# A change to a kernel

A Trainium2 kernel in raw Bass. Each change is traced through the code before it is run; then its result is given, and at the end why.

## The inputs

From the reference program:

~~~python
D_MODEL = 1024
BATCH = 1
SEQ = 128
DEPTH = 2
DEC_BATCH = 1
DEC_SEQ = 1024
PAST_LEN = 128
GRID_W = 64
N_BRANCH = 3
NA_HEADS = 8
NA_HEAD_DIM = 64
NA_WIDTH = NA_HEADS * NA_HEAD_DIM
NA_WIN_ROWS = 8
NA_WIN_COLS = 16
FNET_GROUPS = 4
FNET_GROUP_DIM = 128
FNET_WIDTH = FNET_GROUPS * FNET_GROUP_DIM
DIFF_HEADS = 4
DIFF_QK_DIM = 64
DIFF_V_DIM = 2 * DIFF_QK_DIM
DIFF_WIDTH = DIFF_HEADS * DIFF_V_DIM
BRANCH_WIDTH = 512
IN_WIDTH = 4 * NA_WIDTH + 2 * FNET_WIDTH + 4 * DIFF_WIDTH + N_BRANCH * D_MODEL
ROPE_BASE = 10000.0
EPS = 1e-6
Q_BLOCK = 128
NEG_INF = -1e30
kernel_name = "hybrid_diffusion_na_fnet_diffattn_step"
F32 = jnp.float32
_drawn_inputs = setup_inputs
def setup_inputs(seed: int = 0) -> dict:
    key = jax.random.key(seed)
    ks = jax.random.split(key, 24)
    n = jax.random.normal
    D = D_MODEL
    return {
        "x_prompt": n(ks[0], (BATCH, SEQ, D), F32),
        "x_sample": n(ks[1], (DEC_BATCH, DEC_SEQ, D), F32),
        "cache_na_k": n(ks[2], (DEC_BATCH, DEPTH, NA_HEADS, PAST_LEN, NA_HEAD_DIM), F32),
        "cache_na_v": n(ks[3], (DEC_BATCH, DEPTH, NA_HEADS, PAST_LEN, NA_HEAD_DIM), F32),
        "cache_diff_k": n(ks[4], (DEC_BATCH, DEPTH, DIFF_HEADS, PAST_LEN, 2 * DIFF_QK_DIM), F32),
        "cache_diff_v": n(ks[5], (DEC_BATCH, DEPTH, DIFF_HEADS, PAST_LEN, DIFF_V_DIM), F32),
        "c": n(ks[6], (DEC_BATCH, D), F32),
        "c_ctx": n(ks[7], (D,), F32),
        "norm_g": 1.0 + 0.02 * n(ks[8], (DEPTH, D), F32),
        "w_mod": 0.5 * D ** -0.5 * n(ks[9], (DEPTH, D, 3 * D), F32),
        "b_mod": 0.01 * n(ks[10], (DEPTH, 3 * D), F32),
        "w_in": D ** -0.5 * n(ks[11], (DEPTH, D, IN_WIDTH), F32),
        "na_rpb": 0.1 * n(ks[12], (DEPTH, NA_HEADS, 2 * NA_WIN_ROWS - 1, 2 * NA_WIN_COLS - 1), F32),
        "fnet_w": FNET_WIDTH ** -0.5 * n(ks[13], (DEPTH, FNET_WIDTH, FNET_WIDTH), F32),
        "diff_lq1": 0.1 * n(ks[14], (DEPTH, DIFF_QK_DIM), F32),
        "diff_lk1": 0.1 * n(ks[15], (DEPTH, DIFF_QK_DIM), F32),
        "diff_lq2": 0.1 * n(ks[16], (DEPTH, DIFF_QK_DIM), F32),
        "diff_lk2": 0.1 * n(ks[17], (DEPTH, DIFF_QK_DIM), F32),
        "diff_subln_g": 1.0 + 0.02 * n(ks[18], (DEPTH, DIFF_V_DIM), F32),
        "w_branch": BRANCH_WIDTH ** -0.5 * n(ks[19], (DEPTH, N_BRANCH, BRANCH_WIDTH, D), F32),
        "w_out": D ** -0.5 * n(ks[20], (DEPTH, D, D), F32),
        "final_g": 1.0 + 0.02 * n(ks[21], (D,), F32),
    }
def setup_inputs(seed=0):
    import zlib
    import numpy as np
    out = dict(_drawn_inputs(seed))
    spreads = {}
    factors = {'cache_na_k': 6.031,
     'cache_na_v': 5.075,
     'cache_diff_k': 4.796,
     'cache_diff_v': 4.496,
     'norm_g': 2.93,
     'b_mod': 4.14,
     'na_rpb': 39.32,
     'diff_lq1': 4.379,
     'diff_lk1': 5.297,
     'diff_lq2': 4.386,
     'diff_lk2': 6.101,
     'diff_subln_g': 8.0,
     'final_g': 7.519}
    for name, (base, spread) in spreads.items():
        noise = np.random.default_rng([zlib.crc32(name.encode()), seed]).standard_normal(out[name].shape)
        drawn = base * np.exp(spread * noise) if base else spread * noise
        out[name] = jnp.asarray(drawn.astype(out[name].dtype))
    for name, factor in factors.items():
        out[name] = (out[name] * factor).astype(out[name].dtype)
    return out
~~~

## The kernel

This version passes the check below. Parts that the changes do not touch are left out, as marked.

~~~python
import math
from collections import namedtuple
import numpy as np
import concourse.bass as bass
from concourse import mybir
F32 = mybir.dt.float32
F32R = mybir.dt.float32r
ALU = mybir.AluOpType
ACT = mybir.ActivationFunctionType
AX = mybir.AxisListType
P = 128
DEPTH = 2
D = 1024
KT = D // P
TL = 1024
TC = 128
T = TL + TC
TILES = T // P
LT = TL // P
CH = 384
NC = T // CH
PAST = 128
GW = 64
NA_BATCHES = 4 * LT + 2
WIN = 8
HEADS = 4
# ... lines 27 to 31 left out
FILL = 3
def plan():
    out = [("m", 0, "", i) for i in range(MODS)]
    for l in range(DEPTH):
        for ph in ("na", "fn", "df"):
            if ph == "fn":
                out += [("u", l, ph, g) for g in range(HEADS)]
# ... lines 39 to 45 stand in the diff
            out.append(("b", l, "", i))
            if l + 1 < DEPTH:
# ... lines 48 to 50 left out
STREAM = plan()
CHUNK = {c: i for i, c in enumerate(STREAM)}
SPLIT = [c for c in STREAM if c[0] != "m"]
SPLIT_NO = {c: i for i, c in enumerate(SPLIT)}
JOBS = [c for c in SPLIT if c[0] != "g"]
JOB_NO = {c: i for i, c in enumerate(JOBS)}
# ... lines 57 to 63 left out
def window(t):
    rows = TL // GW
# ... lines 66 to 70 left out
def na_tiles(t):
# ... lines 72 to 74 left out
    nk = n * GW
    tiles = [(P * j, P * j + P, lo // 2 + j) for j in range(4)] + [(nk, nk + PAST, TILES)]
    return tiles + ([(512, nk, lo // 2 + 4)] if nk > 512 else [])
def build(nc, x_prompt, x_sample, cache_na_k, cache_na_v, cache_diff_k, cache_diff_v, cvec, norm_g, w_mod,
# ... lines 79 to 81 left out
    TB = T * 4
# ... lines 83 to 91 left out
    hhi = keep("hhi", [P, KT, T], F32R)
    hlo = keep("hlo", [P, KT, T], F32R)
# ... lines 94 to 113 left out
    TK = T + PAST
# ... lines 115 to 129 left out
    vhi = pl("vhi", [P, TILES + 1, P], F32R)
    vlo = pl("vlo", [P, TILES + 1, P], F32R)
# ... lines 132 to 135 left out
    gst = pl("gst", [P, T])
    zs = pl("zs", [P, T])
    obuf = pl("obuf", [P, T])
    stat = pl("stat", [P, 2, 8])
    na_at = pl.at
    xi = pl("xi", [P, TK])
# ... lines 142 to 148 left out
    vT = pl("vT", [P, T])
# ... lines 150 to 153 left out
    aTh = pl("aTh", [P, LT + 1, 2 * P], F32R)
    aTl = pl("aTl", [P, LT + 1, 2 * P], F32R)
# ... lines 156 to 159 left out
    xi_d = pl("xi_d", [P, TK])
    xh_d = pl("xh_d", [P, TK], F32R)
    xl_d = pl("xl_d", [P, TK], F32R)
    xr = pl("xr", [P, TK])
    xc = pl("xc", [P, TK])
    vT_d = pl("vT_d", [P, T])
    sqo = nc.alloc_sbuf_tensor_at("sqo", [P, T], F32, offset=pl.at)
    rso = nc.alloc_sbuf_tensor_at("rso", [P, T], F32, offset=pl.at + TB)
# ... lines 168 to 204 left out
    ps = nc.alloc_psum_tensor("ps", [P, 8, 512], F32)
    flat = ps[:].rearrange("p b n -> p (b n)")
    def group(g):
        return ps[:, 3 * g:3 * g + NC, 0:CH]
# ... lines 209 to 218 left out
    S = namedtuple("Semaphores", names)(*[nc.alloc_semaphore(n) for n in names])
# ... lines 220 to 227 left out
    def evacuated(*c):
        who = ROUTE[c[0]]
        return evacs[who], sum(ROUTE[x[0]] == who for x in JOBS[:JOB_NO[c] + 1])
# ... lines 231 to 247 left out
    with nc.Block() as block:
        @block.sync
        def _(sp):
            issued = [0]
            def weights_to(n_end):
# ... lines 253 to 280 left out
            def place(n, h, lo, l, ph, p):
                sp.wait_ge(S.x_split, 2 * n + 1)
                for e in range(2):
# ... lines 284 to 297 stand in the diff
                    weights_to(CHUNK["g", l, "", i] + 4)
                    n = l * 3 * KT + i
                    sp.wait_ge(S.fil_evac, 3 * (n + 1))
                    sp.dma_start(gates_dram[i], gst[:]).then_inc(S.g_store, 16)
# ... lines 302 to 306 left out
            sp.dma_start(xtok[:, 0:LT, :], x_sample[0].rearrange("(t p) d -> p t d", p=P)).then_inc(S.xtok_ready, 16)
            sp.dma_start(xtok[:, LT, :], x_prompt[0]).then_inc(S.xtok_ready, 16)
            weights_to(MODS + 2)
            barrier(sp)
            for l in range(DEPTH):
# ... lines 312 to 348 left out
                for m in range(HEADS):
                    weights_to(CHUNK["w", l, "fn", m] + 4)
                    sp.wait_ge(*evacuated("w", l, "fn", m))
# ... lines 352 to 356 left out
                for h in range(HEADS):
                    n, u = 2 * HEADS * l + HEADS + h, l * HEADS + h
                    if h:
                        sp.wait_ge(S.ck_done, n)
                        sp.wait_ge(S.vc_lo, n)
# ... lines 362 to 371 stand in the diff
                    gate_stores(l, "df", h)
                    sp.wait_ge(S.o_store, 16 * n)
                    sp.wait_ge(S.k_store, 32 * (n + 1))
                sp.wait_ge(S.out_ready, (l + 1) * HEADS)
                sp.dma_start(outs_dram[2, HEADS - 1], obuf[:]).then_inc(S.o_store, 16)
# ... lines 377 to 398 left out
                for m in range(KT):
                    weights_to(CHUNK["o", l, "", m] + 3)
                    if m >= 2:
                        sp.wait_ge(*evacuated("o", l, "", m - 2))
# ... lines 403 to 410 left out
            sp.wait_ge(S.fin_st1, 16 * (TILES // 2))
# ... lines 412 to 418 stand in the diff
                    pe.wait_ge(*evacuated(*JOBS[j - 2]))
                for k in range(kt):
                    if rows_ready is not None:
                        pe.wait_ge(rows_ready[0], rows_ready[1] + k + 1)
                    for a, b in ((whi, mhi), (whi, mlo), (wlo, mhi)):
# ... lines 424 to 443 stand in the diff
                return x
            def cached_keys(n):
                pe.wait_ge(S.kv_load, 32 * (n + 1))
                transposed(6, [ck[:]]).then_inc(S.ck_done, 1)
            def new_keys(n, x):
# ... lines 449 to 461 stand in the diff
                return mm(out, q, kkl[:, e, k0:k1], start=False, stop=True)
# ... lines 463 to 481 left out
            for l in range(DEPTH):
# ... lines 483 to 486 left out
                for p in range(HEADS):
                    n, u = 2 * HEADS * l + p, l * HEADS + p
                    u0, b0 = u * 2 * TILES, u * NA_BATCHES
                    if p:
                        pe.wait_ge(S.na_b, u0)
                        pe.wait_ge(S.fil_evac, 3 * (l * 3 * KT + FILL * p))
                    job(("q", l, "na", p), hhi, hlo, (S.h_ready, KT * l) if p == 0 else None)
# ... lines 494 to 503 stand in the diff
                        bank = 3 * e
                        if t == LT:
                            x = score(ps[:, bank, 0:P], e, t, TL + PAST, TK)
                        else:
                            lo, rows, _ = window(t)
                            k0, nk = lo * GW, rows * GW
# ... lines 510 to 514 left out
                    def probs_t(t, e):
                        pe.wait_ge(S.na_p, u0 + 2 * t + e + 1)
                        for k, _, first, count, bank in na_batches(t, e):
                            if k >= 2:
                                pe.wait_ge(S.na_ptc, b0 + k - 1)
                            for j in range(count):
                                c0, c1, _ = na_tiles(t)[first + j]
                                x = nc.tensor.transpose(ps[0:c1 - c0, bank, j * P:(j + 1) * P], sn[:, e, c0:c1], ident[:])
                            x.then_inc(S.na_pt, 1)
                    def values(t):
# ... lines 525 to 527 left out
                        tiles = na_tiles(t)
                        for j, (c0, c1, vtile) in enumerate(tiles):
                            kk = c1 - c0
                            for a, b in ((vhi, pth), (vlo, pth), (vhi, ptl)):
                                x = mm(ps[:, 5, 0:2 * P], a[0:kk, vtile, :], b[0:kk, j], start=(j == 0 and a is vhi and b is pth),
                                       stop=(j == len(tiles) - 1 and b is ptl))
                        x.then_inc(S.na_pv, 1)
                    pe.wait_ge(S.q_placed, 64 * (n + 1))
# ... lines 536 to 541 stand in the diff
                        probs_t(t, 0)
                        if t + 1 < TILES:
# ... lines 544 to 550 stand in the diff
                job(("u", l, "fn", 0), hhi, hlo)
                for g in range(HEADS):
# ... lines 553 to 558 left out
                    pe.wait_ge(*evacuated("u", l, "fn", g))
# ... lines 560 to 585 left out
                def square_sums(n, chunks):
                    pe.wait_ge(S.sqo_ready, n + 1)
                    for c in chunks:
                        if c == 2:
# ... lines 590 to 595 stand in the diff
                    if h:
                        pe.wait_ge(S.df_e, 2 * n9)
# ... lines 598 to 610 stand in the diff
                        if t == LT:
                            x = score(ps[:, 3 * m, 0:P], m, t, TL + PAST, TK)
                        else:
                            for b, (k0, k1) in enumerate(((0, 512), (512, 1024), (1024, 1152))):
                                x = score(ps[:, 3 * m + b, 0:k1 - k0], m, t, k0, k1)
                        x.then_inc(S.df_s, 1)
                    def probs_t(t, g):
                        if g == 0:
                            pe.wait_ge(S.df_p, n9 + t + 1)
                        elif t == LT:
                            return
                        if t or g:
                            pe.wait_ge(S.df_ptc, g0 + 3 * t + g)
                        for j in range(3 if t < LT else 1):
                            kt = 3 * g + j
# ... lines 626 to 664 stand in the diff
                    b = i // KT
                    job(("b", l, "", i), omh[b], oml[b], (S.o_lo, 3 * BK * l + b * BK) if i % KT == 0 else None)
# ... lines 667 to 678 left out
        def _(act):
            fn = nc.scalar.activation
            split = [0]
            def split_to(s_end):
                while split[0] < min(s_end, len(SPLIT)):
                    s = split[0]
                    n, kt = CHUNK[SPLIT[s]], chunk_k(SPLIT[s])
                    act.wait_ge(*loaded_no(n))
                    if s >= 2:
                        act.wait_ge(S.w_used, s - 1)
                    fn(whi[:, s % 2, 0:kt, :], wraw[:, n % 2, 0:kt, :], ACT.Copy).then_inc(S.w_hi, 1)
                    split[0] += 1
# ... lines 691 to 694 left out
            def filled(l, ph, p, i, bank):
                g, n = divmod(i, NC)
                c = ("g", l, "", FILL * (p + (HEADS if ph == "df" else 0)) + g)
                at = l * 3 * KT + c[3]
# ... lines 699 to 714 left out
            def cached_keys(n, outs):
                act.wait_ge(S.ck_done, n + 1)
                for out in outs:
                    x = fn(out[:, TL:TL + PAST], ps[:, 6, 0:P], ACT.Copy)
                x.then_inc(S.ck_used, 1)
            def gate_tanh(l, ph, p):
                g = projected("z", l, ph, p)
                at = l * 3 * KT + FILL * (p + (HEADS if ph == "df" else 0))
# ... lines 723 to 731 stand in the diff
                if n:
                    act.wait_ge(S.k_store, 32 * n)
                fn(kout[:], ps[:, 6, 0:P], ACT.Copy).then_inc(S.kc_used, 1)
                for i, (bank, a, b) in enumerate(((7, 0, 4), (6, 4, 8), (7, 8, 9))):
                    act.wait_ge(S.v_done, 3 * n + i + 1)
                    src = ps[:, bank, 0:(b - a) * P].rearrange("p (t n) -> p t n", n=P)
# ... lines 738 to 744 stand in the diff
                    return
                if m >= 3:
                    act.wait_ge(S.sq_added, (KT - 1) * i + m - 2)
                fn(sq[:, m % 2, :], xT[:, m, :], ACT.Square).then_inc(S.sq_ready, 1)
            act.wait_ge(S.setup_load, 16 * 5)
            fn(cth[:], craw[:], ACT.Tanh, scale=0.5).then_inc(S.cth_ready, 1)
            act.wait_ge(S.lprod_ready, 1)
            fn(lexp[:], lprod[:], ACT.Exp).then_inc(S.cth_ready, 1)
# ... lines 753 to 757 left out
            for l in range(DEPTH):
# ... lines 759 to 768 left out
                for p in range(HEADS):
# ... lines 770 to 774 left out
                    fn(by_chunk(xh[:, 0:T]), g, ACT.Copy, scale=0.125).then_inc(S.act_evac, 1)
                    g = projected("k", l, "na", p)
                    act.wait_ge(S.x_split, 2 * n + 1)
# ... lines 778 to 785 stand in the diff
                        act.wait_ge(S.na_b, u0 + 2 * t + e + 1)
                        fn(sn[:, e, 0:nk], sn[:, e, 0:nk], ACT.Exp, bias=stat[:, e, 2:3],
                           accum_out=stat[:, e, 3:4]).then_inc(S.na_e, 1)
                    def highs(t, e):
                        for k, _, first, count, bank in na_batches(t, e):
                            act.wait_ge(S.na_pt, b0 + k + 1)
                            if e == 0 and first == 0 and t:
                                act.wait_ge(S.na_pv, TILES * u + t)
                            for out, src in na_copies(t, e, first, count, bank, pth):
                                x = fn(out, src, ACT.Copy)
                            x.then_inc(S.na_pth, 1)
# ... lines 797 to 808 left out
                for g in range(HEADS):
# ... lines 810 to 825 left out
                    fn(ft[:, TL:], ps[:, 7, 0:P], ACT.Copy).then_inc(S.f_ctx, 1)
                    act.drain()
                    act.wait_ge(S.q_done, 2 * n + 2)
                    fn(fhi[:, g, :], ft[:], ACT.Copy).then_inc(S.f_hi, 1)
                for m in range(HEADS):
                    g = projected("z", l, "fn", m)
                    if m:
                        act.wait_ge(*evacuated("w", l, "fn", m - 1))
# ... lines 834 to 853 stand in the diff
                    act.wait_ge(S.x_split, 2 * n + 1)
# ... lines 855 to 864 stand in the diff
                        act.wait_ge(S.df_m, 2 * (n9 + t) + m + 1)
                        if t >= 3 and m == 0:
                            act.wait_ge(S.df_pt, g0 + 3 * (t - 2))
                        fn(e[:, t % (3 - m), 0:nk], flat[:, 1536 * m:1536 * m + nk], ACT.Exp,
                           bias=stat[:, t % 2, m:m + 1], accum_out=stat[:, t % 2, 2 + m:3 + m]).then_inc(S.df_e, 1)
                    def highs(t, g):
                        if t == LT and g:
                            return
                        if g == 0 and t % 2 == 0 and t >= 2:
                            act.wait_ge(S.df_pv, u * 5 + t // 2)
                        act.wait_ge(S.df_pt, g0 + 3 * t + g + 1)
                        w = 3 if t < LT else 1
                        fn(aTh[:, 3 * g:3 * g + w, (t % 2) * P:(t % 2 + 1) * P],
# ... lines 878 to 895 stand in the diff
                    act.wait_ge(o_load[i % 2], 16 * (n // 2 + 1))
                    fn(omh[i // BK][:, i % BK, :], oraw[:, i % 2, :], ACT.Copy).then_inc(S.o_hi, 1)
                def y_high(m):
                    act.wait_ge(S.y_added, l * 2 * KT + KT + m + 1)
                    act.wait_ge(S.w_used, SPLIT_NO["b", l, "", 2 * KT - 1] + 1)
                    fn(hhi[:, m, :], ysum[:, m, :], ACT.Copy).then_inc(S.y_hi, 1)
# ... lines 902 to 924 left out
        def _(dve):
# ... lines 926 to 948 left out
            for l in range(DEPTH):
# ... lines 950 to 971 left out
                for m in range(KT):
                    if m + 1 < KT:
                        dve.drain()
                        scaled(m + 1)
                    h_low(m)
                def silu_gate(g, tanh, out):
                    ths[0] += 1
                    dve.wait_ge(S.th_ready, ths[0])
                    v.scalar_tensor_tensor(out=by_chunk(out[:]), in0=by_chunk(tanh[:]), scalar=1.0, in1=g,
                                           op0=ALU.add, op1=ALU.mult).then_inc(S.dve_evac, 1)
                def value_lows(n):
                    for i, (bank, a, b) in enumerate(((7, 0, 4), (6, 4, 8), (7, 8, 9))):
                        dve.wait_ge(S.v_hi, 3 * n + i + 1)
                        src = ps[:, bank, 0:(b - a) * P].rearrange("p (t n) -> p t n", n=P)
                        v.tensor_tensor(vlo[:, a:b, :], src, vhi[:, a:b, :].bitcast(F32), ALU.subtract
                                        ).then_inc(S.v_lo, 1)
# ... lines 988 to 994 stand in the diff
                        c0 = 1536 * e
# ... lines 996 to 998 left out
                        if t == LT:
                            v.tensor_copy(sn[:, e, 0:P], flat[:, c0:c0 + P])
                            v.tensor_reduce(st[:, 0:1], flat[:, c0:c0 + P], AX.X, ALU.max)
                            dve.drain()
                            v.tensor_scalar(st[:, 2:3], st[:, 0:1], -1.0, None, ALU.mult).then_inc(S.na_b, 1)
                            return
                        _, m, at = window(t)
                        nk = m * GW
# ... lines 1007 to 1014 left out
                    def normed(t, e):
                        st = stat[:, e]
                        nk = P if t == LT else window(t)[1] * GW + PAST
                        dve.wait_ge(S.na_e, u0 + 2 * t + e + 1)
                        v.reciprocal(st[:, 4:5], st[:, 3:4])
                        dve.drain()
                        v.tensor_scalar(sn[:, e, 0:nk], sn[:, e, 0:nk], st[:, 4:5], None, ALU.mult
                                        ).then_inc(S.na_p, 1)
                    def lows(t, e):
                        for k, _, first, count, bank in na_batches(t, e):
                            dve.wait_ge(S.na_pth, b0 + k + 1)
                            for (out, src), (hi, _) in zip(na_copies(t, e, first, count, bank, ptl),
                                                           na_copies(t, e, first, count, bank, pth)):
                                x = v.tensor_tensor(out, src, hi.bitcast(F32), ALU.subtract)
                            x.then_inc(S.na_ptc, 1)
                    def gated(t):
# ... lines 1031 to 1033 left out
                        for e in range(2):
                            r = slice(64 * e, 64 * e + 64)
                            x = v.tensor_tensor(obuf[r, P * t:P * t + P], ps[r, 5, P * e:P * e + P],
                                                zs[r, P * t:P * t + P], ALU.mult)
# ... lines 1038 to 1045 stand in the diff
                            gated(t - 1)
                        lows(t, 0)
# ... lines 1048 to 1056 left out
                for g in range(HEADS):
# ... lines 1058 to 1071 left out
                    for i in range(2):
                        bank = 3 * (g % 2) + 2 * i
# ... lines 1074 to 1088 left out
                def head_out(u):
                    dve.wait_ge(S.rso_ready, u + 1)
                    v.scalar_tensor_tensor(out=obuf[:], in0=obuf[:], scalar=subg[:, l:l + 1], in1=rso[:],
                                           op0=ALU.mult, op1=ALU.mult)
                    dve.drain()
                    v.tensor_tensor(obuf[:], obuf[:], zs[:], ALU.mult).then_inc(S.out_ready, 1)
                dve.wait_ge(S.rope_load, 32 * (l + 1))
                for h in range(HEADS):
                    n, u = 2 * HEADS * l + HEADS + h, l * HEADS + h
                    n9 = u * TILES
                    for r in range(2):
                        dve.wait_ge(*evacuated("qk"[r], l, "df", h))
                        v.stream_shuffle(xr[:, 0:TL], xi_d[:, 0:TL], [(i + 16) % 32 for i in range(32)])
                        dve.drain()
                        v.tensor_tensor(xr[:, 0:TL], xr[:, 0:TL], sinT[:], ALU.mult)
# ... lines 1104 to 1119 stand in the diff
                        v.reciprocal(st[:, 4:6], st[:, 2:4])
# ... lines 1121 to 1126 stand in the diff
                    def lows(t, g):
                        if t == LT and g:
                            return
                        dve.wait_ge(S.df_pth, u * (3 * LT + 1) + 3 * t + g + 1)
                        w = 3 if t < LT else 1
                        at = (slice(None), slice(3 * g, 3 * g + w), slice((t % 2) * P, (t % 2 + 1) * P))
                        v.tensor_tensor(aTl[at], ps[:, 6, 0:w * P].rearrange("p (t n) -> p t n", n=P),
                                        aTh[at].bitcast(F32), ALU.subtract).then_inc(S.df_ptc, 1)
                    def out_pair(pair):
                        w = 2 * P if pair < 4 else P
                        dve.wait_ge(S.df_pv, 5 * u + pair + 1)
                        if pair == 0:
# ... lines 1139 to 1155 stand in the diff
                for i in range(3 * BK):
                    dve.wait_ge(S.o_hi, l * 3 * BK + i + 1)
# ... lines 1158 to 1163 left out
                for i in range(3 * KT):
# ... lines 1165 to 1167 left out
                    dve.wait_ge(S.w_used, SPLIT_NO["b", l, "", i] + 1)
# ... lines 1169 to 1199 left out
        def _(pool):
            g_ = nc.gpsimd
            split = [0]
            def split_to(s_end):
                while split[0] < min(s_end, len(SPLIT)):
                    s = split[0]
                    n, kt = CHUNK[SPLIT[s]], chunk_k(SPLIT[s])
                    pool.wait_ge(S.w_hi, s + 1)
                    g_.tensor_tensor(wlo[:, s % 2, 0:kt, :], wraw[:, n % 2, 0:kt, :],
                                     whi[:, s % 2, 0:kt, :].bitcast(F32), ALU.subtract).then_inc(S.w_lo, 1)
                    split[0] += 1
# ... lines 1211 to 1225 left out
            for l in range(DEPTH):
                for ph in ("na", "fn", "df"):
                    for p in range(HEADS):
                        n = 2 * HEADS * l + (HEADS if ph == "df" else 0) + p
                        if ph == "fn":
                            split_to(SPLIT_NO["u", l, ph, 0] + min(p, 2) + 3)
                            pool.wait_ge(S.f_hi, l * HEADS + p + 1)
                            g_.tensor_tensor(flo[:, p, :], ft[:], fhi[:, p, :].bitcast(F32), ALU.subtract
                                             ).then_inc(S.f_lo, 1)
# ... lines 1235 to 1241 stand in the diff
                                pool.wait_ge(S.xh_ready, 2 * (l * HEADS + p) + r + 1)
                            w = (T, TK)[r]
# ... lines 1244 to 1247 left out
                        if ph == "na":
                            u = l * HEADS + p
                            pool.wait_ge(S.mask_load, 16 * (l + 1))
                            pool.wait_ge(S.bias_load, 128 * (u + 1))
# ... lines 1252 to 1258 stand in the diff
                        for i in range(FILL):
                            split_to(SPLIT_NO["g", l, "", FILL * (p + (HEADS if ph == "df" else 0)) + i] + 2)
# ... lines 1261 to 1264 left out
                for i in range(3 * KT):
                    split_to(SPLIT_NO["b", l, "", i] + 2)
                    if i >= KT:
                        pool.wait_ge(*evacuated("b", l, "", i))
# ... lines 1269 to 1340 left out
~~~

## The check

Each version is built for the chip and then run in the instruction-level simulator with its race detector on. The run must end, and the outputs must be finite and agree with the reference within bounds. A version can fail by a data race, a semaphore race, a deadlock, NaN or inf, wrong values, a read of memory that it has not written, or a refusal by the build. The simulator fills memory that was never written with NaN and refuses most reads of bytes that still belong to an earlier tile.

## Change 1, to the kernel above

~~~diff
--- before.py
+++ after.py
@@ -39,7 +39,7 @@
                 out += [(r, l, ph, m) for m in range(HEADS) for r in "zw"]
                 continue
             for p in range(HEADS):
-                out += [(r, l, ph, p) for r in "qkzv"]
+                out += [(r, l, ph, p) for r in "qkvz"]
                 at = FILL * (p + (HEADS if ph == "df" else 0))
                 out += [("g", l, "", at + i) for i in range(FILL)]
         for i in range(3 * KT):
@@ -284,14 +284,14 @@
                     for r, x in enumerate((h, lo)):
                         sp.dma_start(qq[64 * r:64 * r + 64, e, :].bitcast(F32),
                                      x[64 * e:64 * e + 64, 0:T].bitcast(F32)).then_inc(S.q_placed, 16)
-                weights_to(CHUNK["z", l, ph, p] + 3)
+                weights_to(CHUNK["v", l, ph, p] + 3)
                 sp.wait_ge(S.x_split, 2 * n + 2)
                 for x, kk in ((h, kkh), (lo, kkl)):
                     for e in range(2):
                         for r in range(2):
                             sp.dma_start(kk[64 * r:64 * r + 64, e, :].bitcast(F32),
                                          x[64 * e:64 * e + 64, :].bitcast(F32)).then_inc(S.k_placed, 16)
-                weights_to(CHUNK["v", l, ph, p] + 3)
+                weights_to(CHUNK["z", l, ph, p] + 3)
             def gate_stores(l, ph, p):
                 first = FILL * (p + (HEADS if ph == "df" else 0))
                 for i in range(first, first + FILL):
@@ -362,10 +362,10 @@
                     sp.dma_start(ck[:], cache_diff_k[0, l, h]).then_inc(S.kv_load, 16)
                     sp.dma_start(vraw[:], cache_diff_v[0, l, h]).then_inc(S.kv_load, 16)
                     weights_to(CHUNK["k", l, "df", h] + 2)
+                    place(n, xh_d, xl_d, l, "df", h)
                     if h:
                         sp.wait_ge(S.out_ready, u)
                         sp.dma_start(outs_dram[2, h - 1], obuf[:]).then_inc(S.o_store, 16)
-                    place(n, xh_d, xl_d, l, "df", h)
                     sp.wait_ge(S.v_out, n + 1)
                     sp.dma_start(new_diff_k[0, l, h], kout[:]).then_inc(S.k_store, 16)
                     sp.dma_start(new_diff_v[0, l, h], vout[:]).then_inc(S.k_store, 16)
@@ -412,7 +412,7 @@
         @block.tensor
         def _(pe):
             mm = nc.tensor.matmul
-            def job(c, mhi, mlo, rows_ready=None):
+            def job(c, mhi, mlo, rows_ready=None, between={}):
                 s, j, kt = SPLIT_NO[c], JOB_NO[c], chunk_k(c)
                 pe.wait_ge(S.w_lo, s + 1)
                 if j >= 2:
@@ -424,20 +424,24 @@
                         for n in range(NC):
                             x = mm(ps[:, 3 * (j % 2) + n, 0:CH], a[:, s % 2, k, :], b[:, k, n * CH:(n + 1) * CH],
                                    start=(k == 0 and a is whi and b is mhi), stop=(k == kt - 1 and a is wlo))
-                x.then_inc(S.w_used, 1)
-            def filler(l, ph, p, i, bank):
+                    if k == kt - 1:
+                        x.then_inc(S.w_used, 1)
+                    for step in between.get(k, ()):
+                        step()
+            def filler(l, ph, p, i, bank, k0=0, k1=KT):
                 g, n = divmod(i, NC)
                 c = ("g", l, "", FILL * (p + (HEADS if ph == "df" else 0)) + g)
                 s, at = SPLIT_NO[c], 3 * (l * 3 * KT + c[3]) + n
-                if n == 0:
+                if n == 0 and k0 == 0:
                     pe.wait_ge(S.w_lo, s + 1)
-                if at:
+                if at and k0 == 0:
                     pe.wait_ge(S.fil_evac, at)
-                for k in range(KT):
+                for k in range(k0, k1):
                     for a, b in ((whi, hhi), (whi, hlo), (wlo, hhi)):
                         x = mm(ps[:, bank, 0:CH], a[:, s % 2, k, :], b[:, k, n * CH:(n + 1) * CH],
                                start=(k == 0 and a is whi and b is hhi), stop=(k == KT - 1 and a is wlo))
-                x.then_inc(S.w_used if n == NC - 1 else S.fil_done, 1)
+                if k1 == KT:
+                    x.then_inc(S.w_used if n == NC - 1 else S.fil_done, 1)
             def transposed(bank, srcs):
                 for j, src in enumerate(srcs):
                     x = nc.tensor.transpose(ps[:, bank, j * P:(j + 1) * P], src, ident[:])
@@ -449,13 +453,20 @@
                 pe.wait_ge(S.ck_used, n + 1)
                 pe.wait_ge(S.x_split, 2 * n + 2)
                 transposed(6, [x[:, TL + PAST:]]).then_inc(S.kc_done, 1)
-            def values_to_rows(n, l, ph, p, vt):
-                pe.wait_ge(*evacuated("v", l, ph, p))
-                transposed(7, [vt[:, t * P:(t + 1) * P] for t in range(4)]).then_inc(S.v_done, 1)
-                pe.wait_ge(S.kc_used, n + 1)
-                transposed(6, [vt[:, t * P:(t + 1) * P] for t in range(4, 8)]).then_inc(S.v_done, 1)
-                pe.wait_ge(S.v_lo, 3 * n + 1)
-                transposed(7, [vt[:, LT * P:]]).then_inc(S.v_done, 1)
+            def values_to_rows(n, l, ph, p, vt, i):
+                if i == 0:
+                    pe.wait_ge(*evacuated("v", l, ph, p))
+                if i == 1:
+                    pe.wait_ge(S.kc_used, n + 1)
+                if i == 2:
+                    pe.wait_ge(S.v_lo, 3 * n + 1)
+                transposed((7, 6, 7)[i], [vt[:, t * P:(t + 1) * P] for t in range(4 * i, min(4 * i + 4, TILES))]
+                           ).then_inc(S.v_done, 1)
+            def gate_job(n, l, ph, p, x, vt):
+                def batch(i):
+                    return lambda: values_to_rows(n, l, ph, p, vt, i)
+                job(("z", l, ph, p), hhi, hlo,
+                    between={1: (lambda: new_keys(n, x),), 2: (batch(0),), 3: (batch(1),), 5: (batch(2),)})
             def score(out, e, t, k0, k1):
                 q = qq[:, e, t * P:(t + 1) * P]
                 mm(out, q, kkh[:, e, k0:k1], start=True, stop=False)
@@ -494,10 +505,9 @@
                     if p:
                         pe.wait_ge(S.na_o, TILES * u)
                     cached_keys(n)
-                    for r in "kzv":
-                        job((r, l, "na", p), hhi, hlo)
-                    new_keys(n, xi)
-                    values_to_rows(n, l, "na", p, vT)
+                    job(("k", l, "na", p), hhi, hlo)
+                    job(("v", l, "na", p), hhi, hlo)
+                    gate_job(n, l, "na", p, xi, vT)
                     def scores(t, e):
                         if t >= 1:
                             pe.wait_ge(S.na_b, u0 + 2 * (t - 1) + e + 1)
@@ -536,6 +546,8 @@
                     pe.wait_ge(S.k_placed, 128 * (n + 1))
                     pe.wait_ge(S.vc_lo, n + 1)
                     scores(0, 0)
+                    filler(l, "na", p, 0, 2)
+                    pe.wait_ge(*evacuated("z", l, "na", p))
                     scores(0, 1)
                     pe.wait_ge(S.v_lo, 3 * n + 3)
                     for t in range(TILES):
@@ -544,7 +556,8 @@
                             scores(t + 1, 0)
                             scores(t + 1, 1)
                         probs_t(t, 1)
-                        filler(l, "na", p, t, 2)
+                        if t:
+                            filler(l, "na", p, t, 2)
                         values(t)
                 barrier(pe)
                 pe.wait_ge(S.tab_load, 48 * (l + 1))
@@ -590,6 +603,20 @@
                             pe.wait_ge(S.sso_read, NC * n + 1)
                         mm(ps[:, 6 + c % 2, 0:CH], ones[:], sqo[:, c * CH:(c + 1) * CH], start=True, stop=True
                            ).then_inc(S.sso_done, 1)
+                def values(u, pair, gates):
+                    last = 3 * 2 * (pair + 1) if pair < 4 else 3 * LT + 1
+                    pe.wait_ge(S.df_ptc, u * (3 * LT + 1) + last)
+                    pe.wait_ge(S.fil_evac, 3 * l * 3 * KT + gates)
+                    if pair:
+                        pe.wait_ge(S.df_o, 5 * u + pair)
+                    w = 2 * P if pair < 4 else P
+                    tiles = [*range(LT), TILES] if pair < 4 else [LT]
+                    for j, vtile in enumerate(tiles):
+                        for a, b in ((vhi, aTh), (vlo, aTh), (vhi, aTl)):
+                            x = mm(ps[:, 7, 0:w], a[:, vtile, :], b[:, j, 0:w],
+                                   start=(j == 0 and a is vhi and b is aTh),
+                                   stop=(j == len(tiles) - 1 and b is aTl))
+                    x.then_inc(S.df_pv, 1)
                 for h in range(HEADS):
                     n, u = 2 * HEADS * l + HEADS + h, l * HEADS + h
                     n9, g0, o0 = u * TILES, u * (3 * LT + 1), u * 5
@@ -598,13 +625,17 @@
                         pe.wait_ge(S.fil_evac, 3 * (l * 3 * KT + FILL * (HEADS + h)))
                     job(("q", l, "df", h), hhi, hlo)
                     if h:
-                        square_sums(u - 1, (0, 1, 2))
+                        values(u - 1, 4, FILL * (HEADS + h) * 3)
+                    cached_keys(n)
+                    job(("k", l, "df", h), hhi, hlo)
+                    if h:
+                        pe.wait_ge(S.ck_used, n + 1)
+                        square_sums(u - 1, (0, 1))
+                    job(("v", l, "df", h), hhi, hlo)
+                    if h:
+                        square_sums(u - 1, (2,))
                         pe.wait_ge(S.sso_read, NC * u)
-                    cached_keys(n)
-                    for r in "kzv":
-                        job((r, l, "df", h), hhi, hlo)
-                    new_keys(n, xi_d)
-                    values_to_rows(n, l, "df", h, vT_d)
+                    gate_job(n, l, "df", h, xi_d, vT_d)
                     def scores(t, m):
                         if t >= 1:
                             pe.wait_ge(S.df_e, 2 * (n9 + t - 1) + m + 1)
@@ -626,39 +657,39 @@
                             x = nc.tensor.transpose(ps[:, 6, j * P:(j + 1) * P],
                                                     e1[:, t % 3, kt * P:(kt + 1) * P], ident[:])
                         x.then_inc(S.df_pt, 1)
-                    def values(pair, fillers):
-                        last = 3 * 2 * (pair + 1) if pair < 4 else 3 * LT + 1
-                        pe.wait_ge(S.df_ptc, g0 + last)
-                        pe.wait_ge(S.fil_evac, 3 * (l * 3 * KT + FILL * (HEADS + h)) + fillers)
-                        if pair:
-                            pe.wait_ge(S.df_o, o0 + pair)
-                        w = 2 * P if pair < 4 else P
-                        tiles = [*range(LT), TILES] if pair < 4 else [LT]
-                        for j, vtile in enumerate(tiles):
-                            for a, b in ((vhi, aTh), (vlo, aTh), (vhi, aTl)):
-                                x = mm(ps[:, 7, 0:w], a[:, vtile, :], b[:, j, 0:w],
-                                       start=(j == 0 and a is vhi and b is aTh),
-                                       stop=(j == len(tiles) - 1 and b is aTl))
-                        x.then_inc(S.df_pv, 1)
                     pe.wait_ge(S.q_placed, 64 * (n + 1))
                     pe.wait_ge(S.k_placed, 128 * (n + 1))
                     pe.wait_ge(S.vc_lo, n + 1)
                     scores(0, 0)
+                    pe.wait_ge(S.v_lo, 3 * n + 3)
+                    filler(l, "df", h, 0, 7, 0, 6)
+                    pe.wait_ge(*evacuated("z", l, "df", h))
                     scores(0, 1)
-                    pe.wait_ge(S.v_lo, 3 * n + 3)
-                    for t in range(TILES + 1):
-                        for g in range(3):
-                            if t >= 1:
-                                probs_t(t - 1, g)
-                            if t + 1 < TILES and g < 2:
-                                scores(t + 1, g)
-                        if t < TILES:
-                            if t >= 3:
-                                pe.wait_ge(S.df_o, o0 + (t - 1) // 2)
-                            filler(l, "df", h, t, 7)
-                        if t % 2 == 0 and t >= 2:
-                            values(t // 2 - 1, t + 1)
-                    values(4, TILES)
+                    filler(l, "df", h, 0, 7, 6, KT)
+                    scores(1, 0)
+                    scores(1, 1)
+                    for t in range(1, TILES):
+                        probs_t(t - 1, 0)
+                        if t + 1 < TILES:
+                            scores(t + 1, 0)
+                        if t >= 3:
+                            pe.wait_ge(S.df_o, o0 + (t - 1) // 2)
+                        if t % 2:
+                            scores(t + 1, 1)
+                            probs_t(t - 1, 1)
+                            filler(l, "df", h, t, 7, 0, 3)
+                            probs_t(t - 1, 2)
+                            filler(l, "df", h, t, 7, 3, KT)
+                        else:
+                            filler(l, "df", h, t, 7, 0, 1)
+                            probs_t(t - 1, 1)
+                            filler(l, "df", h, t, 7, 1, KT)
+                            probs_t(t - 1, 2)
+                            if t + 1 < TILES:
+                                scores(t + 1, 1)
+                            values(u, t // 2 - 1, 3 * FILL * (HEADS + h) + t + 1)
+                    probs_t(LT, 0)
+                values((l + 1) * HEADS - 1, 4, 3 * FILL * 2 * HEADS)
                 square_sums((l + 1) * HEADS - 1, (0, 1, 2))
                 barrier(pe)
                 for i in range(3 * KT):
@@ -723,9 +754,11 @@
                 if at:
                     act.wait_ge(S.g_store, 16 * at)
                 fn(by_chunk(gst[:]), g, ACT.Tanh, scale=0.5).then_inc(S.th_ready, 1)
-            def rows(n, l, ph, p, vt):
+                split_to(SPLIT_NO["z", l, ph, p] + 3)
+            def values_out(l, ph, p, vt):
                 g = projected("v", l, ph, p)
                 fn(by_chunk(vt[:]), g, ACT.Copy).then_inc(S.act_evac, 1)
+            def rows(n, l, ph, p):
                 act.wait_ge(S.kv_load, 32 * (n + 1))
                 fn(vhi[:, TILES, :], vraw[:], ACT.Copy).then_inc(S.vc_hi, 1)
                 act.wait_ge(S.kc_done, n + 1)
@@ -738,7 +771,6 @@
                     if i == 2:
                         fn(vout[:], ps[:, bank, 0:P], ACT.Copy).then_inc(S.v_out, 1)
                     fn(vhi[:, a:b, :], src, ACT.Copy).then_inc(S.v_hi, 1)
-                split_to(SPLIT_NO["v", l, ph, p] + 3)
             def squares(i, m):
                 if m == 0:
                     fn(sqs[:], xT[:, 0, :], ACT.Square).then_inc(S.sq_ready, 1)
@@ -778,8 +810,9 @@
                     act.wait_ge(S.q_placed, 64 * (n + 1))
                     cached_keys(n, (xi, xh))
                     keys_out(g, (xi, xh)).then_inc(S.act_evac, 1)
+                    values_out(l, "na", p, vT)
+                    rows(n, l, "na", p)
                     gate_tanh(l, "na", p)
-                    rows(n, l, "na", p, vT)
                     u0, b0 = u * 2 * TILES, u * NA_BATCHES
                     def exps(t, e):
                         nk = P if t == LT else window(t)[1] * GW + PAST
@@ -834,20 +867,24 @@
                     fn(by_chunk(fth[:]), g, ACT.Tanh, scale=0.5).then_inc(S.th_ready, 1)
                     split_to(SPLIT_NO["w", l, "fn", m] + 3)
                 barrier(act)
-                def head_norm(n):
-                    for c in range(NC):
+                def head_norm(n, chunks):
+                    for c in chunks:
                         act.wait_ge(S.sso_done, NC * n + c + 1)
                         fn(rso[:, c * CH:(c + 1) * CH], ps[:, 6 + c % 2, 0:CH], ACT.Ln, bias=eps[:, 0:1],
                            scale=1.0 / P).then_inc(S.sso_read, 1)
-                    act.drain()
-                    fn(rso[:], rso[:], ACT.Exp, scale=-0.5).then_inc(S.rso_ready, 1)
+                    if c == NC - 1:
+                        act.drain()
+                        fn(rso[:], rso[:], ACT.Exp, scale=-0.5).then_inc(S.rso_ready, 1)
+                def head_squares(u):
+                    act.wait_ge(S.df_o, 5 * (u + 1))
+                    fn(sqo[:], obuf[:], ACT.Square).then_inc(S.sqo_ready, 1)
                 for h in range(HEADS):
                     n, u = 2 * HEADS * l + HEADS + h, l * HEADS + h
                     n9, g0 = u * TILES, u * (3 * LT + 1)
                     g = projected("q", l, "df", h)
                     fn(by_chunk(xi_d[:, 0:T]), g, ACT.Copy, scale=0.125).then_inc(S.act_evac, 1)
                     if h:
-                        head_norm(u - 1)
+                        head_squares(u - 1)
                     act.wait_ge(S.rope_done, 2 * u + 1)
                     fn(xh_d[:, 0:T], xi_d[:, 0:T], ACT.Copy).then_inc(S.xh_ready, 1)
                     g = projected("k", l, "df", h)
@@ -855,10 +892,15 @@
                     act.wait_ge(S.q_placed, 64 * (n + 1))
                     cached_keys(n, (xi_d,))
                     keys_out(g, (xi_d,)).then_inc(S.act_evac, 1)
+                    if h:
+                        head_norm(u - 1, (0, 1))
                     act.wait_ge(S.rope_done, 2 * u + 2)
                     fn(xh_d[:], xi_d[:], ACT.Copy).then_inc(S.xh_ready, 1)
+                    values_out(l, "df", h, vT_d)
+                    if h:
+                        head_norm(u - 1, (2,))
+                    rows(n, l, "df", h)
                     gate_tanh(l, "df", h)
-                    rows(n, l, "df", h, vT_d)
                     def exps(t, m):
                         nk = TC if t == LT else TL + PAST
                         e = (e1, e2)[m]
@@ -878,18 +920,27 @@
                            ps[:, 6, 0:w * P].rearrange("p (t n) -> p t n", n=P), ACT.Copy).then_inc(S.df_pth, 1)
                     exps(0, 0)
                     exps(0, 1)
-                    for t in range(TILES + 1):
-                        for step in range(5):
-                            if step in (0, 1, 3) and t >= 1:
-                                highs(t - 1, (0, 1, 0, 2)[step])
-                            if step in (2, 4) and t + 1 < TILES:
-                                exps(t + 1, step // 2 - 1)
-                        if t < TILES:
+                    filled(l, "df", h, 0, 7)
+                    exps(1, 0)
+                    exps(1, 1)
+                    for t in range(1, TILES):
+                        highs(t - 1, 0)
+                        highs(t - 1, 1)
+                        if t + 1 < TILES:
+                            exps(t + 1, 0)
+                        if t % 2:
+                            highs(t - 1, 2)
+                            exps(t + 1, 1)
                             filled(l, "df", h, t, 7)
+                        else:
+                            filled(l, "df", h, t, 7)
+                            highs(t - 1, 2)
+                            if t + 1 < TILES:
+                                exps(t + 1, 1)
+                    highs(LT, 0)
                     split_to(SPLIT_NO["g", l, "", FILL * (HEADS + h) + FILL - 1] + 3)
-                    act.wait_ge(S.df_o, 5 * (u + 1))
-                    fn(sqo[:], obuf[:], ACT.Square).then_inc(S.sqo_ready, 1)
-                head_norm((l + 1) * HEADS - 1)
+                head_squares((l + 1) * HEADS - 1)
+                head_norm((l + 1) * HEADS - 1, (0, 1, 2))
                 barrier(act)
                 for i in range(3 * BK):
                     n = l * 3 * BK + i
@@ -988,7 +1039,6 @@
                 for p in range(HEADS):
                     n, u = 2 * HEADS * l + p, l * HEADS + p
                     u0, b0 = u * 2 * TILES, u * NA_BATCHES
-                    silu_gate(group(JOB_NO["z", l, "na", p] % 2), gst, zs)
                     value_lows(n)
                     def biased(t, e):
                         st = stat[:, e]
@@ -1038,8 +1088,9 @@
                         x.then_inc(S.na_o, 1)
                     dve.wait_ge(S.masked, u + 1)
                     biased(0, 0)
+                    silu_gate(group(JOB_NO["z", l, "na", p] % 2), gst, zs)
+                    normed(0, 0)
                     biased(0, 1)
-                    normed(0, 0)
                     normed(0, 1)
                     for t in range(TILES):
                         if t:
@@ -1104,16 +1155,15 @@
                         v.tensor_tensor(xc[:, 0:TL], xi_d[:, 0:TL], cosT[:], ALU.mult)
                         dve.drain()
                         v.tensor_tensor(xi_d[:, 0:TL], xc[:, 0:TL], xr[:, 0:TL], ALU.add).then_inc(S.rope_done, 1)
-                        if r == 0 and h:
-                            head_out(u - 1)
-                    silu_gate(group(JOB_NO["z", l, "df", h] % 2), gst, zs)
+                    if h:
+                        head_out(u - 1)
                     value_lows(n)
                     def maxes(t, m):
                         nk = TC if t == LT else TL + PAST
                         dve.wait_ge(S.df_s, 2 * (n9 + t) + m + 1)
                         v.tensor_reduce(stat[:, t % 2, m:m + 1], flat[:, 1536 * m:1536 * m + nk], AX.X, ALU.max,
                                         negate=True).then_inc(S.df_m, 1)
-                    def combined(t):
+                    def scaled_e2(t):
                         st = stat[:, t % 2]
                         nk = TC if t == LT else TL + PAST
                         dve.wait_ge(S.df_e, 2 * (n9 + t) + 2)
@@ -1121,6 +1171,9 @@
                         dve.drain()
                         v.tensor_scalar(e2[:, t % 2, 0:nk], e2[:, t % 2, 0:nk], st[:, 5:6], neglam[:, l:l + 1],
                                         ALU.mult, ALU.mult)
+                    def combined(t):
+                        st = stat[:, t % 2]
+                        nk = TC if t == LT else TL + PAST
                         dve.drain()
                         v.scalar_tensor_tensor(out=e1[:, t % 3, 0:nk], in0=e1[:, t % 3, 0:nk], scalar=st[:, 4:5],
                                                in1=e2[:, t % 2, 0:nk], op0=ALU.mult, op1=ALU.add).then_inc(S.df_p, 1)
@@ -1139,17 +1192,32 @@
                             dve.wait_ge(S.o_store, 16 * n)
                         v.tensor_copy(obuf[:, 2 * P * pair:2 * P * pair + w], ps[:, 7, 0:w]).then_inc(S.df_o, 1)
                     maxes(0, 0)
+                    silu_gate(group(JOB_NO["z", l, "df", h] % 2), gst, zs)
                     maxes(0, 1)
-                    for t in range(TILES + 1):
-                        for g in range(3):
-                            if t >= 1:
-                                lows(t - 1, g)
-                            if t + 1 < TILES and g < 2:
-                                maxes(t + 1, g)
-                        if t < TILES:
+                    maxes(1, 0)
+                    scaled_e2(0)
+                    combined(0)
+                    maxes(1, 1)
+                    for t in range(1, TILES):
+                        lows(t - 1, 0)
+                        if t % 2:
+                            maxes(t + 1, 0)
+                            scaled_e2(t)
+                            lows(t - 1, 1)
+                            maxes(t + 1, 1)
+                            lows(t - 1, 2)
                             combined(t)
-                        if t % 2 == 0 and t >= 2:
+                        else:
+                            scaled_e2(t)
+                            lows(t - 1, 1)
+                            if t + 1 < TILES:
+                                maxes(t + 1, 0)
+                            combined(t)
+                            lows(t - 1, 2)
+                            if t + 1 < TILES:
+                                maxes(t + 1, 1)
                             out_pair(t // 2 - 1)
+                    lows(LT, 0)
                     out_pair(4)
                 head_out((l + 1) * HEADS - 1)
                 barrier(dve)
@@ -1235,7 +1303,7 @@
                             continue
                         x0, x1, x2 = (xi, xh, xl) if ph == "na" else (xi_d, xh_d, xl_d)
                         for r in range(2):
-                            split_to(SPLIT_NO["kz"[r], l, ph, p] + 2)
+                            split_to(SPLIT_NO["kv"[r], l, ph, p] + 2)
                             if ph == "na":
                                 pool.wait_ge(*evacuated("qk"[r], l, ph, p))
                             else:
@@ -1252,7 +1320,7 @@
                             for e in range(2):
                                 x = g_.tensor_tensor(bias[:, e], bias[:, e], mask[:], ALU.add)
                             x.then_inc(S.masked, 1)
-                        split_to(SPLIT_NO["v", l, ph, p] + 2)
+                        split_to(SPLIT_NO["z", l, ph, p] + 2)
                         pool.wait_ge(S.vc_hi, n + 1)
                         g_.tensor_tensor(vlo[:, TILES, :], vraw[:], vhi[:, TILES, :].bitcast(F32), ALU.subtract
                                          ).then_inc(S.vc_lo, 1)
~~~

### Trace

1. Hunks in order.
- `plan`: weight order q,k,v,z instead of q,k,z,v; shifts CHUNK, SPLIT_NO, JOB_NO.
- `place`: the two `weights_to` names swap; the df `place` moves before the `out_ready` wait and `obuf` store.
- `job` gains `between`; `filler` gains `k0,k1`; `values_to_rows` is cut into three batches; `gate_job` runs them inside z.
- PE na: order k, v, z; filler 0 (bank 2) before `scores(0, 1)`.
- PE df: `values` hoisted, pair 4 deferred to the next head; `square_sums` spread (banks 6, 7); loop re-interleaved.
- ACT: `values_out` split from `rows`, `gate_tanh` last, `head_norm` by chunks, `head_squares`.
- DVE: `silu_gate` after the first scores, `head_out` after both ropes, `scaled_e2` split off `combined`.
- Pool: `split_to` names swapped.

2. Parities. Each na or df head adds four jobs, and fn adds an even count per layer (4 u, 8 z/w), as do b (24) and, by its loop, o (8). So q and v use group 0 (banks 0-2), k and z group 1 (3-5). `scores(0,0)` in na writes banks 0 and up, and filler 0 bank 2: both need v evacuated, which batch 0's `pe.wait_ge(*evacuated("v", ...))` gives. `scores(0,1)` writes from bank 3: `evacuated("z", ...)` stands before it. The next q waits on v, the next k on z, through `JOBS[j - 2]`. Counts per route keep their order: z is on DVE by `dve_evac`, q, k, v on ACT.

3. Is z's weight split before ACT blocks in `rows`? `rows` waits `kc_done`, which PE gives inside z, and z waits `w_lo`. `projected` is left out. The printed df code narrows it: between the q evacuation and `x_split, 2 * n + 1` no other split stands on ACT, while Pool's `split_to(SPLIT_NO["k"]+2)` needs the third weight before that x_split. So `projected` must split at least one position ahead, and `projected("v")` then splits z, needing only k used. Pool's "kv"+2 asks for the same positions as "kz"+2 did. The loads likewise: "v"+3 covers the old third position.

4. Inside z. `w_used` is attached to the last matmul at k=7; `between` keys are 1,2,3,5, on banks 6, 7, 6, 7, apart from banks 3-5, so no `first_mm` clears z's sums. Key transpose waits `ck_used`; batch 1 waits `kc_used`; batch 2 waits `v_lo, 3n+1`, so bank 7 was read by ACT and DVE. ACT's `rows` no longer sits behind `gate_tanh`, and DVE's `value_lows` no longer sits behind `silu_gate`; neither needs z. No cycle.

5. Does filler output overwrite something silu still reads? ACT's `gate_tanh` fills `gst`; `filled` is partly left out but `gate_stores` sends `gst`. In df, `filled(…, 0, 7)` follows `exps(0, 1)`, which waits `df_m` +2, given by `maxes(0, 1)` after `silu_gate` on DVE's FIFO. In na the ACT loop is left out and unchanged; highs for e=0 needs probabilities, hence DVE past silu. `zs` is safe too: `head_out(u-1)` precedes `silu_gate`, and `value_lows` stands between them, whose last `v_hi` wait leads back through ACT and PE's batch 2 to `v_lo` 3n+1, a DVE increment after `head_out`.

6. na start: PE scores(0,0), filler 0, z wait; DVE biased(0,0), silu, normed(0,0), biased(0,1); ACT gate_tanh, exps(0,0). `normed(0,0)` needs only exps(0,0), which needs `na_b` u0+1. `na_b` and `na_e` keep the order e=0, e=1. g0's split needs only v used, and Pool's "z"+2 covers it.

7. Deferred pair 4. After q of head h, `values(u-1, 4, …)` waits `df_ptc` 25 per head, `df_o` 5(u-1)+4, and `fil_evac` through all earlier heads (FILL·3·(HEADS+h); 72 at the end). ACT's `head_squares(u-1)` waits `df_o` 5u, from DVE `out_pair(4)`, which waits this PE work; q needs none of them, its weight split by ACT in the previous head's `filled`. `vhi` tile 8 and aTh are rewritten only after ACT passed that wait.

8. Square sums. Bank 6 held cached keys: `ck_used` n+1 waited. Chunk 0 goes to bank 6, chunk 1 to 7 (out_pair(4) read, through `sqo_ready`), chunk 2 to 6 after `sso_read` +1. `sso_read, NC * u` stands before z reuses 6 and 7. ACT: keys_out, norm(0,1), rope_done, v, norm(2). DVE's second rope waits only keys_out; `head_out` then waits `rso_ready`. SP's `place` now comes before `out_ready`, needing no head_out. No cycle.

9. df loop, t=1. PE: probs(0,0) on df_p from combined(0); scores(2,0) and (2,1) on exps(1,·); probs(0,1) on lows(0,0). ACT: highs(0,0), highs(0,1), exps(2,0), highs(0,2), exps(2,1), filled(1). DVE: lows, maxes(2,0), scaled_e2(1), lows, maxes(2,1), lows, combined(1). Each wait has its producer earlier.

10. t=2: filler(2) cut at k=1 around probs(1,1), bank 7 against bank 6; ACT exps(3,0) needs maxes(3,0), after lows(1,1), whose highs is already issued. values pair 0 waits df_ptc 6 and fil_evac through t=2. t=3 waits df_o +1 before filler. t=8: pair 3 waits 24; probs_t(LT,0) needs combined(8), df_ptc 24; highs(LT,0) needs df_pv +4, issued.

11. Slots. exps(t+1,1) rewrites e2[(t+1)%2] after maxes(t+1,1), later on DVE than combined(t-1). e1 has three slots under `df_pt` 3(t-2). stat columns 4, 5 of tile t lie in the other slot from maxes(t+1). The scaled e2 is followed by the drain opening `combined`. Filler 0 in bank 7 waits `v_lo` 3n+3, past batch 2's readers.

12. Space: nothing is allocated. `sqo` and `rso` live longer, to the v job; the lines that decide what shares their bytes later are left out. The Trainium skill (PSUM page) makes two engines on one bank and quadrant an error; the banks above are separated by waits.

13. Weighing: no fault followed to a failure. The riskiest new access is filler 0 in bank 7 of df with `gst` behind it, closed by `v_lo, 3 * n + 3` and by `maxes(0, 1)` standing after `silu_gate`. The residual risk is the unseen `projected`. The forecast is a pass.

Verdict before the run: it passes the check (chance of passing: 83 in 100).

### Result

The version passed the check.

## Why change 1 passed

A near version failed with a data race:

~~~text
PsumBankConflict: PSUM bank conflict (core 0): PE WRITE(ps) and the earlier DVE READ(ps) both use PSUM bank 7, partitions 0-31, and nothing orders them: the earlier instruction is DVE instruction #817 and engine PE is only synchronized with DVE instructions through #815.
Prior Instruction I-26910 : DVE TensorTensor wait:S[v_hi]>=15 out=[dt.float32r@vlo_80_set+1024:[[1280, 128], [1, 128]]] in=[dt.float32@ps_set+3584:[[4096, 128], [1, 128]], dt.float32@vhi_79_set+1024:[[1280, 128], [1, 128]]] op=AluOpType.subtract  update:S[v_lo]++1
[cut]
~~~

From that version to this one:

~~~diff
--- before.py
+++ after.py
@@ -662,4 +662,5 @@
                     pe.wait_ge(S.vc_lo, n + 1)
                     scores(0, 0)
+                    pe.wait_ge(S.v_lo, 3 * n + 3)
                     filler(l, "df", h, 0, 7, 0, 6)
                     pe.wait_ge(*evacuated("z", l, "df", h))
@@ -668,5 +669,4 @@
                     scores(1, 0)
                     scores(1, 1)
-                    pe.wait_ge(S.v_lo, 3 * n + 3)
                     for t in range(1, TILES):
                         probs_t(t - 1, 0)
~~~

The place most easily broken is `filler(l, "df", h, 0, 7, 0, 6)`, which now starts before z is evacuated and writes PSUM bank 7. Batch 2 of `values_to_rows` has just put a transposed value tile there; ACT copies it to `vout` and `vhi`, then DVE subtracts it into `vlo`. The line before the filler, `pe.wait_ge(S.v_lo, 3 * n + 3)`, holds PE until that last subtraction. The subtraction itself waits for `v_hi`, so the ACT copies are covered too.

The near version had the same wait after `scores(1, 1)`, behind both parts of filler 0. Its message names a PE write against DVE instruction #817, waiting `v_hi` >= 15, with input offset 3584 = 7 × 512, which is bank 7. With n = 4, the first df head of layer 0, 15 is 3n + 3, so this is batch 2's subtraction. PE was ordered only through #815, likely the first of the three, from batch 2's own wait for `v_lo` 3n + 1.

The deciding rule is that two engines on one bank and quadrant need an order; the Trainium skill's PSUM page and the message both state it. The page says the chip raises an error and corrupts reads there.

The trace in hindsight. Step 11 decided it: "Filler 0 in bank 7 waits `v_lo` 3n+3, past batch 2's readers" is exactly the order that the near version lacked, and step 13 ranks that access as the riskiest. Recounted: 25 `df_ptc` per head is 3·8 + 1, 72 is 3·3·8, and pair 3 waits for 24.

Steps 3, 5, 6 and 12 rest partly on left-out lines: `projected`, the na loops on ACT, and what shares the bytes of `sqo` and `rso`. The pass settles those doubts for the simulator's check. No run shows it on a chip.

To carry over. When a matmul group is moved earlier into a PSUM bank that other engines still evacuate, check that the wait for the last reader of that bank stands before the group's first matmul, not merely before a later use of the same data.
